# A change to a kernel

A Trainium2 kernel in Tile for eight cores. Each change is traced through the code before it is run; then its result is given, and at the end why.

## The inputs

From the reference program:

~~~python
D_MODEL = 1024
BATCH = 1
SEQ = 2048
DEPTH = 1
EPS = 1e-6
HG_HEADS = 8
HG_DK = 128
HG_DV = 128
HG_KW = HG_HEADS * HG_DK
HG_WIDTH = HG_HEADS * HG_DV
HG_CHUNK = 64
M2_HEADDIM = 64
M2_WIDTH = D_MODEL
M2_HEADS = M2_WIDTH // M2_HEADDIM
M2_GROUPS = 2
M2_STATE = 128
M2_CONV = 4
M2_CHUNK = 128
M2_CONV_DIM = M2_WIDTH + 2 * M2_GROUPS * M2_STATE
MIX_WIDTH = HG_WIDTH + M2_WIDTH
IN_COLS = 2 * HG_KW + 2 * HG_WIDTH + M2_WIDTH + M2_CONV_DIM + M2_HEADS
kernel_name = "hymba_style_hgrn2_mamba2_hybrid"
_first_inputs = setup_float32
_narrow_inputs = setup_float32
~~~

The reference program's inputs, by name, type and shape, before any split over the cores:

~~~text
x: bfloat16 [1, 2048, 1024]
norm_w: bfloat16 [1, 1024]
w_in: bfloat16 [1, 1024, 6672]
hg_lb_logits: bfloat16 [2, 1024]
hg_norm_w: bfloat16 [1, 1024]
m2_conv_w: bfloat16 [1, 4, 1536]
m2_conv_b: bfloat16 [1, 1536]
m2_dt_bias: bfloat16 [1, 16]
m2_a_log: bfloat16 [1, 16]
m2_d_skip: bfloat16 [1, 16]
m2_norm_w: bfloat16 [1, 1024]
w_out: bfloat16 [1, 2048, 1024]
final_norm_w: bfloat16 [1024]
~~~

## The kernel

This version passes the check below. Parts that the changes do not touch are left out, as marked.

~~~python
import numpy as np
import concourse.bass as bass
from concourse import mybir
BF = mybir.dt.bfloat16
F32 = mybir.dt.float32
U16 = mybir.dt.uint16
I32 = mybir.dt.int32
AF = mybir.ActivationFunctionType
OP = mybir.AluOpType
EPS = 1e-6
NP = 4
GROUPS = [list(range(8))]
def input_shard_spec():
    return {}
def kernel(tc, ins, outs):
    nc = tc.nc
    x, w_in, w_out, out = ins["x"], ins["w_in"], ins["w_out"], outs[0]
    import ml_dtypes
    bf = ml_dtypes.bfloat16
    i128 = np.arange(128)
# ... lines 21 to 27 stand in the diff
            if s == t:
                lev[0, s, t] = 1
# ... lines 30 to 38 stand in the diff
        P = lambda n, b: es.enter_context(tc.sbuf_pool(name=n, bufs=b))
        one = P("one", 1)
        p1 = P("p1", 1)
        p2 = P("p2", 2)
        p3 = P("p3", 3)
        psA = es.enter_context(tc.psum_pool(name="psA", bufs=2))
        psL = es.enter_context(tc.psum_pool(name="psL", bufs=1))
        pj = lambda: psA.tile([128, 512], F32, name="pj", tag="pj")
        gen = lambda: psA.tile([128, 512], F32, name="gen", tag="gen")
        acc = lambda: psA.tile([128, 512], F32, name="acc", tag="acc")
        pjb = lambda: psA.tile([128, 1024], BF, name="pjb", tag="pj")
# ... lines 50 to 60 stand in the diff
        ident = cb_t[:, 0:128]
# ... lines 62 to 139 stand in the diff
            y = p2.tile([128, n], F32, name=name + "y", tag=f"rsy{n}")
            yi = y[:].bitcast(I32)
            v.tensor_scalar(yi, a[:].bitcast(I32), 1, None, op0=OP.logical_shift_right)
            v.tensor_scalar(yi, yi, -1.0, 1597463007.0, op0=OP.mult, op1=OP.add)
            v.tensor_scalar(a[:], a[:], -0.5, None, op0=OP.mult)
            u = p2.tile([128, n], F32, name=name + "u", tag=f"rsu{n}")
# ... lines 146 to 163 stand in the diff
            nc.vector.tensor_scalar(xn[0:n], xt, rs[0:n], None, op0=OP.mult)
            pt = genb() if i % 2 else pjb()
# ... lines 166 to 176 stand in the diff
        norm_tr(xs1[0:64, 1, :], 64, [(mine[2][:], 0, 64)], 5)
        with tc.collective(replica_groups=GROUPS, shared_outs=[h[:] for h in hTg], sems=3) as cc:
            for p in range(3):
# ... lines 180 to 185 stand in the diff
        nc.vector.tensor_tensor(mx[:], lg[:, 0:1], lg[:, 1:2], op=OP.max)
        ex = one.tile([128, 2], F32, name="ex")
        nc.vector.tensor_scalar(ex[:], lg[:], mx[:], None, op0=OP.subtract)
        nc.scalar.activation(ex[:], ex[:], AF.Exp)
        sm = one.tile([128, 1], F32, name="sm")
        nc.vector.tensor_tensor(sm[:], ex[:, 0:1], ex[:, 1:2], op=OP.add)
        nc.vector.reciprocal(sm[:], sm[:])
        lbt = one.tile([128, 4], F32, name="lbt")
        nc.vector.tensor_tensor(lbt[:, 0:1], ex[:, 0:1], sm[:], op=OP.mult)
        nc.vector.tensor_tensor(lbt[:, 1:2], ex[:, 1:2], sm[:], op=OP.mult)
        nc.vector.tensor_scalar(lbt[:, 2:3], lbt[:, 1:2], -0.5, None, op0=OP.mult)
        nc.vector.tensor_scalar(lbt[:, 1:2], lbt[:, 1:2], 0.5, None, op0=OP.mult)
        nc.vector.tensor_tensor(lbt[:, 3:4], lbt[:, 0:1], lbt[:, 1:2], op=OP.add)
        hk = one.tile([128, 2], F32, name="hk")
        nc.vector.tensor_scalar(hk[:], lbt[:, 1:3], 0.5, None, op0=OP.mult)
# ... lines 201 to 215 stand in the diff
        nc.vector.memset(H32[:], 0.0)
        att_b = [one.tile([128, 4, 128], BF, name=f"att{i}") for i in range(2)]
        for a in att_b:
            nc.gpsimd.memset(a[:], 0.0)
# ... lines 220 to 223 left out
        st = {"S": S_bf, "H": H_bf, "xr": None}
        def tokmm(p, c, k, o, r):
            if p == 0:
                nc.tensor.matmul(o, lhsT=hT0[:, k, c * 128:(c + 1) * 128], rhs=r, start=(k == 0), stop=(k == 7))
            else:
                for h in range(2):
# ... lines 230 to 261 stand in the diff
                hh = hTg[p - 1]
                rhs = lambda k: hh[:, :, k, :]
            def proj(n):
                ps = pj()
                for k in range(8):
                    nc.tensor.matmul(ps[:], lhsT=W[n][:, k, :], rhs=rhs(k), start=(k == 0), stop=(k == 7))
# ... lines 268 to 315 stand in the diff
                    for j in range(4):
                        sl = slice(32 * j, 32 * j + 32)
                        nc.tensor.matmul(pl(l)[sl, c, :], lhsT=Kt[:, sl, c], rhs=Qt[:, sl, c], start=True, stop=True,
                                         tile_position=(0, 32 * j))
            compact(0, K, q)
            Q = p2.tile([128, 128, 4], BF, name="Q")
            Fb = p1.tile([128, 128, 4], BF, name="Fb")
            nc.vector.tensor_copy(Fb[:], F[:])
            nc.vector.tensor_tensor(Q[:], q[:], Fb[:], op=OP.mult)
# ... lines 325 to 344 stand in the diff
                Tv = Tb[:].rearrange("p (b h) c -> p b h c", h=2)
                Tfv = Tf[:].rearrange("p (b h) c -> p b h c", h=2)
                bc = lambda a: a.unsqueeze(2).to_broadcast([128, nb2, m, 4])
                if nb2 == 1:
                    nc.vector.tensor_tensor(Qv[:, 0, 1], Qv[:, 0, 1], Tv[:, 0, 0].unsqueeze(1).to_broadcast([128, m, 4]), op=OP.mult)
                    nc.vector.tensor_tensor(Kv[:, 0, 0], Kv[:, 0, 0], Tv[:, 0, 1].unsqueeze(1).to_broadcast([128, m, 4]), op=OP.mult)
# ... lines 351 to 353 left out
                else:
                    nc.vector.tensor_tensor(Qv[:, :, 1], Qv[:, :, 1], bc(Tv[:, :, 0]), op=OP.mult)
                    nc.vector.tensor_tensor(Kv[:, :, 0], Kv[:, :, 0], bc(Tv[:, :, 1]), op=OP.mult)
                Tn = p2.tile([128, nb2, 4], F32, name=f"T{l}")
                nc.vector.tensor_tensor(Tn[:], Tfv[:, :, 0], Tfv[:, :, 1], op=OP.mult)
                if nb2 > 1:
                    Tnb = p2.tile([128, nb2, 4], BF, name=f"Tb{l}")
# ... lines 361 to 363 left out
            M = p2.tile([128, 4, 32], BF, name="M")
            nc.vector.tensor_tensor(M[:], pl(0), maskD.unsqueeze(1).to_broadcast([128, 4, 32]), op=OP.mult)
            for l in range(1, 6):
                nc.vector.copy_predicated(M[:], cu_t[:, l * 32:(l + 1) * 32].unsqueeze(1).to_broadcast([128, 4, 32]), pl(l))
            att = att_b[p % 2]
            for j in range(4):
# ... lines 370 to 377 stand in the diff
            for c in range(4):
                nc.tensor.transpose(ktv[:, c, :], K[:, :, c], ident)
            kts = p1.tile([128, 4, 128], BF, name="kts")
            nc.scalar.copy(kts[:], ktv)
            yield
            kv = gen()
# ... lines 384 to 386 left out
            yield
            o = acc()
            ov = o[:].rearrange("p (c t) -> p c t", c=4)
            for c in range(4):
                nc.tensor.matmul(ov[:, c, :], lhsT=v[:, c, :], rhs=att[:, c, :], start=True, stop=False)
                nc.tensor.matmul(ov[:, c, :], lhsT=st["S"][:], rhs=Q[:, :, c], start=False, stop=True)
                nc.vector.scalar_tensor_tensor(S32[:], S32[:], Tf[:, 0, c:c + 1], kvv[:, c, :], op0=OP.mult, op1=OP.add)
                Sn = p3.tile([128, 128], BF, name="S_bf")
                nc.gpsimd.tensor_copy(Sn[:], S32[:])
                st["S"] = Sn
            yield
            sq = p2.tile([128, 512], BF, name="osq")
            nc.scalar.activation(sq[:], o[:], AF.Square)
            og = p2.tile([128, 512], BF, name="og")
            nc.vector.tensor_tensor(og[:], o[:], T["g"][:], op=OP.mult)
            yield
# ... lines 403 to 447 stand in the diff
                sl = slice(c * 128, (c + 1) * 128)
                nc.tensor.matmul(cbp[:, sl], lhsT=BT[:, sl], rhs=CT[:, sl], start=True, stop=True)
            cbm = p1.tile([128, 4, 128], BF, name="cbm")
            nc.vector.tensor_tensor(cbm[:], cbp[:].rearrange("p (c t) -> p c t", c=4), tri.unsqueeze(1).to_broadcast([128, 4, 128]), op=OP.mult)
# ... lines 452 to 487 stand in the diff
                                                   hp[:, c * 128 + h * 64:c * 128 + (h + 1) * 64], op0=OP.mult, op1=OP.add)
# ... lines 489 to 529 stand in the diff
            nc.scalar.activation(jk[:], res[:], AF.Square, accum_out=ss[:])
            fp = gen()
            nc.tensor.matmul(fp[:, 0:1], lhsT=pair_t[:], rhs=ss[:], start=True, stop=True)
            rs = rsqrt(fp[:, 0:1], 1.0 / 1024, EPS, 1, "fin")
            yb = p2.tile([128, 512], BF, name="yb")
            nc.vector.scalar_tensor_tensor(yb[:], res[:], rs[:], fwb[:], op0=OP.mult, op1=OP.mult)
            ya = p1.tile([128, 8, 512], BF, name="ya")
            with tc.collective(replica_groups=GROUPS, shared_outs=[ya[:]], sems=1) as cc:
                cc.remote_dma_broadcast_einops(ya[:], yb[:], remote_sem=cc.sems[0], repeat="R p f -> S p R f")
                cc.wait_inc(cc.sems[0], 16, acquire=[ya[:]])
# ... lines 540 to 559 stand in the diff
~~~

## The check

Each version is built for the chip and then run in the instruction-level simulator with its race detector on. The run must end, and the outputs must be finite and agree with the reference within bounds. A version can fail by a data race, a semaphore race, a deadlock, NaN or inf, wrong values, a read of memory that it has not written, or a refusal by the build. The simulator fills memory that was never written with NaN and refuses most reads of bytes that still belong to an earlier tile. Tile gives a tile its slot at its first write; tiles of one tag take their slots in the order in which the code first writes them, while other ready work may be reordered; a deadlock over slots is found when the kernel is built.

## Change 1, to the kernel above

~~~diff
--- before.py
+++ after.py
@@ -21,7 +21,7 @@
     ident_np = np.eye(128)
     tri_np = (i128[:, None] <= i128[None, :]).astype(np.float32)
     gt_np = (i128[:, None] > i128[None, :]).astype(np.float32)
-    s32 = np.arange(32)
+    pair_np = ((i128[:, None] % 64) == (i128[None, :] % 64)).astype(np.float32)
     lev = np.zeros((6, 32, 32))
     for s in range(32):
         for t in range(s, 32):
@@ -30,9 +30,8 @@
             else:
                 lev[(s ^ t).bit_length(), s, t] = 1
     lev_np = np.tile(lev.transpose(1, 0, 2).reshape(32, 192), (4, 1))
-    cbf = nc.inline_tensor(np.concatenate([ident_np, tri_np, gt_np, lev_np], 1).astype(bf), name="cbf")
+    cbf = nc.inline_tensor(np.concatenate([ident_np, tri_np, gt_np, lev_np, pair_np[:, 0:64]], 1).astype(bf), name="cbf")
     cu = nc.inline_tensor(lev_np.astype(np.uint16), name="cu")
-    pair_np = ((i128[:, None] % 64) == (i128[None, :] % 64)).astype(np.float32)
     cf = nc.inline_tensor(pair_np, name="cf")
     from contextlib import ExitStack
     with ExitStack() as es:
@@ -50,11 +49,13 @@
         genb = lambda: psA.tile([128, 1024], BF, name="genb", tag="gen")
         pid = nc.sync.partition_id()
         pig = nc.gpsimd.partition_id()
+        gid = pid // 4
+        gig = pig // 4
         x0 = one.tile([128, 4, 1024], BF, name="x0")
         xs1 = one.tile([128, 2, 1024], BF, name="xs1")
         for j in range(4):
             nc.sync.dma_start(out=x0[:, j, :], in_=x[0, j * 128:(j + 1) * 128, :])
-        cb_t = one.tile([128, 576], BF, name="cb_t")
+        cb_t = one.tile([128, 640], BF, name="cb_t")
         nc.gpsimd.dma_start(out=cb_t[:], in_=cbf[:, :])
         nwb = one.tile([128, 8], BF, name="nwb")
         nc.gpsimd.dma_start(out=nwb[:], in_=ins["norm_w"][0].rearrange("(k p) -> p k", p=128))
@@ -62,78 +63,56 @@
         tri = cb_t[:, 128:256]
         gtm = cb_t[:, 256:384]
         maskD = cb_t[:, 384:416]
+        pairb = cb_t[:, 576:640]
         wv = w_in[0].rearrange("(k p) c -> p k c", p=128)
-        gid = pid // 4
-        gig = pig // 4
         W = {}
-        wdt = one.tile([128, 8, 2], BF, name="wdt")
-        def loadw(n, o):
-            W[n] = one.tile([128, 8, 128], BF, name="w_" + n)
-            nc.sync.dma_start(out=W[n][:], in_=wv[:, :, bass.ds(o, 128)])
+        def loadw(n, o, w=128, tw=None):
+            W[n] = one.tile([128, 8, tw or w], BF, name="w_" + n)
+            nc.sync.dma_start(out=W[n][:, :, 0:w], in_=wv[:, :, bass.ds(o, w)])
+        bcol = (pid % 2) * 64 + ((pid // 2) % 2) * 256 + gid * 128
+        bcog = (pig % 2) * 64 + ((pig // 2) % 2) * 256 + gig * 128
         loadw("q", pid * 128)
         loadw("f", pid * 128 + 1024)
+        loadw("bc", bcol + 6144, 64)
         for pp in range(2):
             nc.sync.dma_start(out=xs1[pp * 64:(pp + 1) * 64, 0, :], in_=x[0, bass.ds(pid * 64 + (pp + 1) * 512, 64), :])
         nc.sync.dma_start(out=xs1[0:64, 1, :], in_=x[0, bass.ds(pid * 64 + 3 * 512, 64), :])
-        loadw("i", pid * 128 + 2048)
+        loadw("i", pid * 128 + 2048, 128, 130)
+        nc.sync.dma_start(out=W["i"][:, :, 128:130], in_=wv[:, :, bass.ds(pid * 2 + 6656, 2)])
         loadw("xs", pid * 128 + 5120)
-        loadw("B", gid * 128 + 6144)
-        loadw("C", gid * 128 + 6400)
         loadw("g", pid * 128 + 3072)
         loadw("z", pid * 128 + 4096)
-        nc.sync.dma_start(out=wdt[:], in_=wv[:, :, bass.ds(pid * 2 + 6656, 2)])
         lgb = one.tile([128, 2], BF, name="lgb")
         nc.gpsimd.dma_start(out=lgb[:], in_=ins["hg_lb_logits"].rearrange("l c -> c l")[bass.ds(pig * 128, 128), :])
-        cwb = one.tile([128, 3, 4], BF, name="cwb")
-        cbr = one.tile([1, 3, 128], BF, name="cbr")
-        ones5 = one.tile([1, 512], BF, name="ones5")
-        nc.vector.memset(ones5[:], 0.5)
+        cwb = one.tile([128, 2, 4], BF, name="cwb")
+        cbr = one.tile([1, 192], BF, name="cbr")
         cwv = ins["m2_conv_w"][0].rearrange("k c -> c k")
-        for j, o in enumerate([pig * 128, gig * 128 + 1024, gig * 128 + 1280]):
-            nc.gpsimd.dma_start(out=cwb[:, j, 0:4], in_=cwv[bass.ds(o, 128), :])
-            nc.gpsimd.dma_start(out=cbr[:, j, :], in_=ins["m2_conv_b"][0:1, bass.ds(o, 128)])
+        for h in range(2):
+            nc.gpsimd.dma_start(out=cwb[h * 64:(h + 1) * 64, 1, :], in_=cwv[bass.ds(bcog + 1024, 64), :])
+        nc.gpsimd.dma_start(out=cbr[:, 128:192], in_=ins["m2_conv_b"][0:1, bass.ds(bcog + 1024, 64)])
+        nc.gpsimd.dma_start(out=cwb[:, 0, :], in_=cwv[bass.ds(pig * 128, 128), :])
+        nc.gpsimd.dma_start(out=cbr[:, 0:128], in_=ins["m2_conv_b"][0:1, bass.ds(pig * 128, 128)])
         prm = one.tile([128, 3, 2], BF, name="prm")
         for j, nme in enumerate(["m2_dt_bias", "m2_a_log", "m2_d_skip"]):
             nc.gpsimd.dma_start(out=prm[:, j, :], in_=ins[nme][0:1, bass.ds(pig * 2, 2)].to_broadcast([128, 2]))
         cu_t = one.tile([128, 192], U16, name="cu_t")
         nc.gpsimd.dma_start(out=cu_t[:], in_=cu[:, :])
-        mixw_b = one.tile([128, 16], BF, name="mixw_b")
-        nc.gpsimd.dma_start(out=mixw_b[:, 0:8], in_=ins["hg_norm_w"][0].rearrange("(k p) -> p k", p=128))
-        nc.gpsimd.dma_start(out=mixw_b[:, 8:16], in_=ins["m2_norm_w"][0].rearrange("(k p) -> p k", p=128))
-        pair_t = one.tile([128, 128], F32, name="pair_t")
-        nc.sync.dma_start(out=pair_t[:], in_=cf[:, :])
-        fwb = one.tile([128, 512], BF, name="fwb")
-        for h in range(2):
-            nc.sync.dma_start(out=fwb[h * 64:(h + 1) * 64, :],
-                              in_=ins["final_norm_w"][h * 512:(h + 1) * 512].rearrange("(o c) -> o c", o=1).to_broadcast([64, 512]))
-        xown = one.tile([128, NP, 512], BF, name="xown")
-        for p in range(NP):
-            for h in range(2):
-                nc.sync.dma_start(out=xown[h * 64:(h + 1) * 64, p, :],
-                                  in_=x[0, bass.ds(pid * 64 + p * 512, 64), h * 512:(h + 1) * 512])
-        wo = one.tile([128, 16, 1024], BF, name="wo")
-        wov = w_out[0].rearrange("(k p) c -> p k c", p=128)
-        for k in range(0, 16, 2):
-            nc.sync.dma_start(out=wo[:, k:k + 2, :], in_=wov[:, k:k + 2, :])
+        hgwb = one.tile([128, 1], BF, name="hgwb")
+        nc.gpsimd.dma_start(out=hgwb[:], in_=ins["hg_norm_w"].rearrange("o c -> c o")[bass.ds(pig * 128, 128), :])
+        mixw_b = one.tile([128, 8], BF, name="mixw_b")
+        nc.gpsimd.dma_start(out=mixw_b[:], in_=ins["m2_norm_w"][0].rearrange("(k p) -> p k", p=128))
         eps = one.tile([128, 2], F32, name="eps")
         nc.vector.memset(eps[:], EPS)
         warm = one.tile([128, 1], F32, name="warm")
         nc.scalar.activation(warm[:], eps[:, 0:1], AF.Sqrt)
         onesb = one.tile([128, 128], BF, name="onesb")
         nc.vector.memset(onesb[:], 1.0)
-        for n in ("q", "f", "i", "xs", "B", "C", "g", "z"):
-            nc.gpsimd.tensor_tensor(W[n][:], W[n][:], nwb[:].unsqueeze(2).to_broadcast([128, 8, 128]), op=OP.mult)
-        nc.gpsimd.tensor_tensor(wdt[:], wdt[:], nwb[:].unsqueeze(2).to_broadcast([128, 8, 2]), op=OP.mult)
-        mixw = one.tile([128, 16], F32, name="mixw")
-        nc.gpsimd.tensor_copy(mixw[:], mixw_b[:])
-        cw = one.tile([128, 3, 4], F32, name="cw")
-        nc.gpsimd.tensor_copy(cw[:], cwb[:])
-        prf = one.tile([128, 3, 2], F32, name="prf")
-        nc.gpsimd.tensor_copy(prf[:], prm[:])
+        ones5 = one.tile([1, 512], BF, name="ones5")
+        nc.vector.memset(ones5[:], 0.5)
         def rstd0(dst, ss, scale):
             nc.scalar.activation(dst, ss, AF.Sqrt, scale=scale, bias=eps[0:dst.shape[0], 0:1])
             nc.vector.reciprocal(dst, dst)
-        def rsqrt(ss, scale, ep, n, name):
+        def rsqrt(ss, scale, ep, n, name, dt=F32):
             v = nc.vector
             a = p2.tile([128, n], F32, name=name + "a", tag=f"rsa{n}")
             v.tensor_scalar(a[:], ss, scale, ep, op0=OP.mult, op1=OP.add)
@@ -146,18 +125,16 @@
             for _ in range(2):
                 v.tensor_tensor(u[:], y[:], y[:], op=OP.mult)
                 v.tensor_tensor(u[:], u[:], a[:], op=OP.mult)
-                v.scalar_tensor_tensor(y[:], u[:], 1.5, y[:], op0=OP.add, op1=OP.mult)
-            return y
+                o = p2.tile([128, n], dt, name=name + "o", tag=f"rso{n}") if _ == 1 else y
+                v.scalar_tensor_tensor(o[:], u[:], 1.5, y[:], op0=OP.add, op1=OP.mult)
+            return o
         hT0 = one.tile([128, 8, 512], BF, name="hT0")
         mine = [one.tile([128, 8, 64], BF, name=f"mine{p}") for p in range(1, NP)]
         hTg = [one.tile([128, 8, 8, 64], BF, name=f"hTg{p}") for p in range(1, NP)]
         def norm_tr(xt, n, dst, i):
             ss = p3.tile([128, 1], F32, name="ss")
             junk = p1.tile([128, 1024], BF, name=f"junk{i % 2}")
-            if i % 3 == 2:
-                nc.vector.tensor_tensor_reduce(junk[0:n], xt, xt, 1.0, 0.0, OP.mult, OP.add, accum_out=ss[0:n])
-            else:
-                nc.scalar.activation(junk[0:n], xt, AF.Square, accum_out=ss[0:n])
+            nc.scalar.activation(junk[0:n], xt, AF.Square, accum_out=ss[0:n])
             rs = p3.tile([128, 1], F32, name="rs")
             rstd0(rs[0:n], ss[0:n], 1.0 / 1024)
             xn = p2.tile([128, 1024], BF, name="xn")
@@ -166,11 +143,8 @@
             ptv = pt[:].rearrange("p (k t) -> p k t", k=8)
             for k in range(8):
                 nc.tensor.transpose(ptv[:, k, 0:n], xn[0:n, k * 128:(k + 1) * 128], ident[0:n, 0:n])
-            for j, (d, lo, hi) in enumerate(dst):
-                if (i + j) % 2:
-                    nc.scalar.copy(d, ptv[:, :, lo:hi])
-                else:
-                    nc.vector.tensor_copy(d, ptv[:, :, lo:hi])
+            for d, lo, hi in dst:
+                nc.vector.tensor_tensor(d, ptv[:, :, lo:hi], nwb[:].unsqueeze(2).to_broadcast([128, 8, hi - lo]), op=OP.mult)
         for j in range(4):
             norm_tr(x0[:, j, :], 128, [(hT0[:, :, j * 128:(j + 1) * 128], 0, 128)], j)
         norm_tr(xs1[:, 0, :], 128, [(mine[0][:], 0, 64), (mine[1][:], 64, 128)], 4)
@@ -180,6 +154,35 @@
                 cc.remote_dma_broadcast_einops(hTg[p][:], mine[p][:], remote_sem=cc.sems[p], repeat="R p k f -> S p R k f")
             for p in range(3):
                 cc.wait_inc(cc.sems[p], 16, acquire=[hTg[p][:]])
+        wo = one.tile([128, 16, 1024], BF, name="wo")
+        xown = one.tile([128, NP, 512], BF, name="xown")
+        fwb = one.tile([128, 512], BF, name="fwb")
+        pair_t = one.tile([128, 128], F32, name="pair_t")
+        gate = hTg[2][0:1, 7, 7, 63:64]
+        def late_loads():
+            wov = w_out[0].rearrange("(k p) c -> p k c", p=128)
+            for k in range(0, 16, 2):
+                nc.gpsimd.tensor_copy(wo[0:1, k, 0:1], gate)
+                nc.sync.dma_start(out=wo[:, k:k + 2, :], in_=wov[:, k:k + 2, :])
+            for p in range(NP):
+                nc.gpsimd.tensor_copy(xown[0:1, p, 0:1], gate)
+                for h in range(2):
+                    nc.sync.dma_start(out=xown[h * 64:(h + 1) * 64, p, :],
+                                      in_=x[0, bass.ds(pid * 64 + p * 512, 64), h * 512:(h + 1) * 512])
+            nc.sync.dma_start(out=pair_t[:], in_=cf[:, :])
+            for h in range(2):
+                nc.sync.dma_start(out=fwb[h * 64:(h + 1) * 64, :],
+                                  in_=ins["final_norm_w"][h * 512:(h + 1) * 512].rearrange("(o c) -> o c", o=1).to_broadcast([64, 512]))
+            for k in range(8, 16):
+                nc.gpsimd.tensor_scalar(wo[:, k, :], wo[:, k, :], mixw[:, k - 8:k - 7], 1.0, op0=OP.mult, op1=OP.mult)
+        mixw = one.tile([128, 8], F32, name="mixw")
+        nc.gpsimd.tensor_copy(mixw[:], mixw_b[:])
+        hgw = one.tile([128, 1], F32, name="hgw")
+        nc.gpsimd.tensor_scalar(hgw[:], hgwb[:], 0.5, None, op0=OP.mult)
+        cw = one.tile([128, 2, 4], F32, name="cw")
+        nc.gpsimd.tensor_copy(cw[:], cwb[:])
+        prf = one.tile([128, 3, 2], F32, name="prf")
+        nc.gpsimd.tensor_copy(prf[:], prm[:])
         lg = one.tile([128, 2], F32, name="lg")
         nc.vector.tensor_copy(lg[:], lgb[:])
         mx = one.tile([128, 1], F32, name="mx")
@@ -201,15 +204,15 @@
         Aneg = one.tile([128, 2], F32, name="Aneg")
         nc.scalar.activation(Aneg[:], prf[:, 1, :], AF.Exp)
         nc.vector.tensor_scalar(Aneg[:], Aneg[:], -1.0, None, op0=OP.mult)
-        dg = one.tile([128, 13, 128], BF, name="dg")
-        for j in range(3):
-            for k in range(4):
-                nc.gpsimd.tensor_scalar(dg[:, j * 4 + k, :], ident, cw[:, j, k:k + 1], 0.5, op0=OP.mult, op1=OP.mult)
+        dg = one.tile([128, 5, 128], BF, name="dg")
+        dgb = one.tile([128, 4, 64], BF, name="dgb")
+        for k in range(4):
+            nc.gpsimd.tensor_scalar(dgb[:, k, :], pairb, cw[:, 1, k:k + 1], 0.5, op0=OP.mult, op1=OP.mult)
+        for k in range(4):
+            nc.gpsimd.tensor_scalar(dg[:, k, :], ident, cw[:, 0, k:k + 1], 0.5, op0=OP.mult, op1=OP.mult)
         for h in range(2):
             sl = slice(h * 64, (h + 1) * 64)
-            nc.gpsimd.tensor_scalar(dg[sl, 12, :], ident[sl], prf[sl, 2, h:h + 1], 1.0, op0=OP.mult, op1=OP.mult)
-        for k in range(16):
-            nc.gpsimd.tensor_scalar(wo[:, k, :], wo[:, k, :], mixw[:, k:k + 1], 0.5 if k < 8 else 1.0, op0=OP.mult, op1=OP.mult)
+            nc.gpsimd.tensor_scalar(dg[sl, 4, :], ident[sl], prf[sl, 2, h:h + 1], 1.0, op0=OP.mult, op1=OP.mult)
         S32 = one.tile([128, 128], F32, name="S32")
         H32 = one.tile([128, 128], F32, name="H32")
         nc.vector.memset(S32[:], 0.0)
@@ -230,32 +233,37 @@
                     nc.tensor.matmul(o[h * 64:(h + 1) * 64], lhsT=hTg[p - 1][:, 2 * c + h, k, :], rhs=r,
                                      start=(k == 0), stop=(k == 7), tile_position=(0, 64 * h))
         def silu2(dst, src, src2, scale=0.5):
+            n = src2.shape[-1]
             t = p2.tile([128, 512], BF, name="sth")
-            nc.scalar.activation(t[:], src2, AF.Tanh, scale=scale)
-            nc.vector.scalar_tensor_tensor(dst, t[:] if len(dst.shape) == 2 else t[:].rearrange("p (c u) -> p c u", c=4), 1.0, src,
+            nc.scalar.activation(t[:, 0:n], src2, AF.Tanh, scale=scale)
+            nc.vector.scalar_tensor_tensor(dst, t[:, 0:n] if len(dst.shape) == 2 else t[:].rearrange("p (c u) -> p c u", c=4), 1.0, src,
                                            op0=OP.add, op1=OP.mult)
+        vall = one.tile([128, 16, 128], BF, name="vall")
+        dtraw = one.tile([128, 16, 2], F32, name="dtraw")
         dts = one.tile([128, 16, 2], F32, name="dts")
         abf = one.tile([128, 16, 2], BF, name="abf")
         af = one.tile([128, 16, 2], F32, name="af")
+        def iproj(p):
+            for c2 in range(2):
+                ps = pj()
+                pv = ps[:, 0:260].rearrange("p (c n) -> p c n", c=2)
+                for c in range(2):
+                    for k in range(8):
+                        tokmm(p, 2 * c2 + c, k, pv[:, c, :], W["i"][:, k, :])
+                sl = slice(4 * p + 2 * c2, 4 * p + 2 * c2 + 2)
+                nc.scalar.copy(vall[:, sl, :], pv[:, :, 0:128])
+                nc.vector.tensor_tensor(dtraw[:, sl, :], pv[:, :, 128:130], prf[:, 0, :].unsqueeze(1).to_broadcast([128, 2, 2]), op=OP.add)
         def dtblock():
-            ps = gen()
-            pv = ps[:, 0:32].rearrange("p (c h) -> p c h", h=2)
-            for p in range(NP):
-                for c in range(4):
-                    for k in range(8):
-                        tokmm(p, c, k, pv[:, 4 * p + c, :], wdt[:, k, :])
-            raw = one.tile([128, 16, 2], F32, name="dtraw")
-            nc.vector.tensor_tensor(raw[:], pv, prf[:, 0, :].unsqueeze(1).to_broadcast([128, 16, 2]), op=OP.add)
             e = one.tile([128, 16, 2], F32, name="dte")
-            nc.scalar.activation(e[:], raw[:], AF.Abs)
+            nc.scalar.activation(e[:], dtraw[:], AF.Abs)
             nc.scalar.activation(e[:], e[:], AF.Exp, scale=-1.0)
             nc.scalar.activation(e[:], e[:], AF.Ln, bias=1.0)
-            nc.vector.tensor_scalar(raw[:], raw[:], 0.0, None, op0=OP.max)
-            nc.vector.tensor_tensor(dts[:], raw[:], e[:], op=OP.add)
+            nc.scalar.activation(warm[:], eps[:, 0:1], AF.Exp)
+            nc.vector.tensor_scalar(dtraw[:], dtraw[:], 0.0, None, op0=OP.max)
+            nc.vector.tensor_tensor(dts[:], dtraw[:], e[:], op=OP.add)
             nc.vector.tensor_tensor(abf[:], dts[:], Aneg[:].unsqueeze(1).to_broadcast([128, 16, 2]), op=OP.mult)
             nc.vector.tensor_copy(af[:], abf[:])
-        def inproj(p):
-            T = {}
+        def inproj(p, T):
             if p == 0:
                 rhs = lambda k: hT0[:, k, :]
             else:
@@ -268,48 +276,79 @@
                 return ps
             cu_ = lambda ps: ps[:].rearrange("p (c u) -> p c u", c=4)
             uc = lambda t: t[:].rearrange("p u c -> p c u")
-            ps = proj("q")
-            T["q"] = p2.tile([128, 128, 4], BF, name="q")
-            silu2(uc(T["q"]), cu_(ps), ps[:])
-            ps = proj("f")
-            th = p1.tile([128, 128, 4], F32, name="th")
-            nc.scalar.activation(uc(th), cu_(ps), AF.Tanh, scale=0.5)
-            T["K"] = p2.tile([128, 128, 4], BF, name="K")
-            nc.vector.tensor_scalar(T["K"][:], th[:], hk[:, 1:2], hk[:, 0:1], op0=OP.mult, op1=OP.add)
-            T["F"] = p2.tile([128, 128, 4], F32, name="F")
-            nc.vector.tensor_scalar(T["F"][:], th[:], lbt[:, 1:2], lbt[:, 3:4], op0=OP.mult, op1=OP.add)
-            T["v"] = p2.tile([128, 4, 128], BF, name="v")
-            ps = pj()
-            pv = ps[:].rearrange("p (c n) -> p c n", c=4)
-            for c in range(4):
-                for k in range(8):
-                    tokmm(p, c, k, pv[:, c, :], W["i"][:, k, :])
-            nc.scalar.copy(T["v"][:], pv)
-            xr = p2.tile([128, 3, 515], BF, name="xr")
+            xr = p2.tile([128, 2, 515], BF, name="xr")
             if p == 0:
                 nc.gpsimd.memset(xr[:, :, 0:3], 0.0)
             else:
                 nc.gpsimd.tensor_copy(xr[:, :, 0:3], st["xr"][:, :, 512:515])
             st["xr"] = xr
-            for j, n in enumerate(("xs", "B", "C")):
-                ps = proj(n)
-                nc.scalar.copy(xr[:, j, 3:515], ps[:])
-            for j, n in enumerate(("xs", "B", "C")):
+            def pq():
+                ps = proj("q")
+                T["q"] = p2.tile([128, 128, 4], BF, name="q")
+                silu2(uc(T["q"]), cu_(ps), ps[:])
+            def pf():
+                ps = proj("f")
+                th = p1.tile([128, 128, 4], F32, name="th")
+                nc.scalar.activation(uc(th), cu_(ps), AF.Tanh, scale=0.5)
+                T["K"] = p2.tile([128, 128, 4], BF, name="K")
+                nc.vector.tensor_scalar(T["K"][:], th[:], hk[:, 1:2], hk[:, 0:1], op0=OP.mult, op1=OP.add)
+                T["F"] = p2.tile([128, 128, 4], F32, name="F")
+                nc.vector.tensor_scalar(T["F"][:], th[:], lbt[:, 1:2], lbt[:, 3:4], op0=OP.mult, op1=OP.add)
+            def pbc():
                 ps = pj()
                 for k in range(4):
-                    nc.tensor.matmul(ps[:], lhsT=dg[:, j * 4 + k, :], rhs=xr[:, j, k:k + 512], start=(k == 0), stop=False)
-                nc.tensor.matmul(ps[:], lhsT=cbr[:, j, :], rhs=ones5[:], start=False, stop=True)
-                T[n] = p2.tile([128, 512], BF, name="c" + n)
-                silu2(T[n][:], ps[:], ps[:], scale=1.0)
-            for n in ("g", "z"):
+                    for h in range(2):
+                        nc.tensor.matmul(ps[h * 64:(h + 1) * 64, :], lhsT=W["bc"][:, 4 * h + k, :], rhs=rhs(4 * h + k),
+                                         start=(k == 0), stop=(k == 3), tile_position=(0, 64 * h))
+                nc.scalar.copy(xr[:, 1, 3:515], ps[:])
+            def pbc2():
+                ps = pj()
+                for k in range(4):
+                    for h in range(2):
+                        nc.tensor.matmul(ps[h * 64:(h + 1) * 64, 0:256], lhsT=dgb[:, k, :], rhs=xr[:, 1, h * 256 + k:h * 256 + k + 256],
+                                         start=(k == 0), stop=False, tile_position=(0, 64 * h))
+                for h in range(2):
+                    nc.tensor.matmul(ps[h * 64:(h + 1) * 64, 0:256], lhsT=cbr[:, 128:192], rhs=ones5[:, 0:256], start=False, stop=True,
+                                     tile_position=(0, 64 * h))
+                bcm = p2.tile([128, 256], BF, name="bcm")
+                silu2(bcm[:], ps[:, 0:256], ps[:, 0:256], scale=1.0)
+                rec = p1.tile([128, 8, 256], BF, name="rec")
+                with tc.collective(replica_groups=GROUPS, shared_outs=[rec[:]], sems=1) as cc:
+                    cc.remote_dma_broadcast_einops(rec[:], bcm[:], remote_sem=cc.sems[0], repeat="R p f -> S p R f")
+                    cc.wait_inc(cc.sems[0], 16, acquire=[rec[:]])
+                T["BC"] = p2.tile([128, 2, 512], BF, name="BC")
+                rv = rec[:].rearrange("p (g b l) f -> p g b l f", g=2, b=2)
+                for l in range(2):
+                    for h in range(2):
+                        nc.sync.dma_start(out=T["BC"][l * 64:(l + 1) * 64, :, h * 256:(h + 1) * 256].unsqueeze(1),
+                                          in_=rv[h * 64:(h + 1) * 64, bass.ds(gid, 1), :, l, :])
+            def pxs():
+                ps = proj("xs")
+                nc.scalar.copy(xr[:, 0, 3:515], ps[:])
+            def pxs2():
+                ps = pj()
+                for k in range(4):
+                    nc.tensor.matmul(ps[:], lhsT=dg[:, k, :], rhs=xr[:, 0, k:k + 512], start=(k == 0), stop=False)
+                nc.tensor.matmul(ps[:], lhsT=cbr[:, 0:128], rhs=ones5[:], start=False, stop=True)
+                T["xs"] = p2.tile([128, 512], BF, name="cxs")
+                silu2(T["xs"][:], ps[:], ps[:], scale=1.0)
+            def pgz(n):
                 ps = proj(n)
                 T[n] = p2.tile([128, 512], BF, name="s" + n)
                 silu2(T[n][:], ps[:], ps[:])
-            return T
-        def hgrn(p, T, mix):
-            q, K, F, v = T["q"], T["K"], T["F"], T["v"]
+            if p == 0:
+                seq = [pq, pf, pbc, lambda: iproj(0), pbc2, pxs, lambda: pgz("g"), pxs2, lambda: pgz("z")]
+            else:
+                seq = [pbc, pq, pbc2, pf, pxs, lambda: pgz("g"), pxs2, lambda: pgz("z")]
+            for f in seq:
+                f()
+                yield f
+        def hgrn(p, T):
+            q, K, F, v = T["q"], T["K"], T["F"], vall[:, 4 * p:4 * p + 4, :]
             pla = psL.tile([128, 4, 4, 32], F32, name="pla")
-            plb = psL.tile([128, 2, 4, 32], F32, name="plb")
+            plb = psL.tile([128, 4, 4, 32], F32, name="plb")
+            p32 = plb[0:64, 2]
+            p64 = plb[64:128, 2:4].rearrange("p a c t -> p (a c t)").rearrange("p (c t) -> p c t", c=4)
             pl = lambda l: pla[:, l] if l < 4 else plb[:, l - 4]
             def compact(l, Kt, Qt):
                 for c in range(4):
@@ -325,20 +364,17 @@
             Tf, Tb, nb, m = F, Fb, 128, 1
             for l in range(1, 8):
                 yield
-                if l == 6:
-                    atp = gen()
-                    atpv = atp[:].rearrange("p (c t) -> p c t", c=4)
                 if l <= 5:
                     compact(l, K, Q)
                 elif l == 6:
                     for c in range(4):
                         for b in (0, 64):
-                            nc.tensor.matmul(atpv[b:b + 32, c, b + 32:b + 64], lhsT=K[:, b:b + 32, c], rhs=Q[:, b + 32:b + 64, c],
-                                             start=True, stop=True, tile_position=(0, b), skip_group_check=True)
+                            nc.tensor.matmul(p32[b // 2:b // 2 + 32, c, :], lhsT=K[:, b:b + 32, c], rhs=Q[:, b + 32:b + 64, c],
+                                             start=True, stop=True, tile_position=(0, b // 2), skip_group_check=True)
                 else:
                     for c in range(4):
-                        nc.tensor.matmul(atpv[0:64, c, 64:128], lhsT=K[:, 0:64, c], rhs=Q[:, 64:128, c],
-                                         start=True, stop=True, tile_position=(0, 0), skip_group_check=True)
+                        nc.tensor.matmul(p64[:, c, :], lhsT=K[:, 0:64, c], rhs=Q[:, 64:128, c],
+                                         start=True, stop=True, tile_position=(0, 64), skip_group_check=True)
                 nb2 = nb // 2
                 Qv = Q[:].rearrange("p (b h m) c -> p b h m c", h=2, m=m)
                 Kv = K[:].rearrange("p (b h m) c -> p b h m c", h=2, m=m)
@@ -370,8 +406,8 @@
                 sl = slice(32 * j, 32 * j + 32)
                 nc.gpsimd.tensor_copy(att[sl, :, sl], M[sl])
             for b in (0, 64):
-                nc.scalar.copy(att[b:b + 32, :, b + 32:b + 64], atpv[b:b + 32, :, b + 32:b + 64])
-            nc.scalar.copy(att[0:64, :, 64:128], atpv[0:64, :, 64:128])
+                nc.scalar.copy(att[b:b + 32, :, b + 32:b + 64], p32[b // 2:b // 2 + 32])
+            nc.scalar.copy(att[0:64, :, 64:128], p64)
             yield
             kt = genb()
             ktv = kt[:, 0:512].rearrange("p (c k) -> p c k", c=4)
@@ -403,45 +439,69 @@
             ssp = gen()
             for c in range(4):
                 nc.tensor.matmul(ssp[:, c:c + 1], lhsT=sq[:, c * 128:(c + 1) * 128], rhs=onesb[:, 0:1], start=True, stop=True)
-            r = rsqrt(ssp[:, 0:4], 1.0 / 128, EPS, 4, "hg")
-            rbf = p2.tile([128, 4], BF, name="rbf")
-            nc.vector.tensor_copy(rbf[:], r[:])
+            rbf = rsqrt(ssp[:, 0:4], 1.0 / 128, EPS, 4, "hg", BF)
             yield
             rps = gen()
             for c in range(4):
                 nc.tensor.matmul(rps[:, c * 128:(c + 1) * 128], lhsT=rbf[:, c:c + 1].to_broadcast([128, 128]), rhs=ident, start=True, stop=True)
-            nc.vector.tensor_tensor(mix[:, 0, :], rps[:], og[:], op=OP.mult)
-        def mamba(p, T, mix):
-            xsT, BT, CT = T["xs"], T["B"], T["C"]
+            mh = p2.tile([128, 512], BF, name="mh")
+            nc.vector.scalar_tensor_tensor(mh[:], rps[:], hgw[:], og[:], op0=OP.mult, op1=OP.mult)
+            T["rcH"] = exch(mh, "H")
+        def exch(m, n):
+            rc = p2.tile([128, 8, 64], BF, name="rc" + n)
+            with tc.collective(replica_groups=GROUPS, shared_outs=[rc[:]], sems=1) as cc:
+                cc.remote_dma_broadcast_einops(rc[:], m[:].rearrange("p (s t) -> p s t", s=8), remote_sem=cc.sems[0],
+                                               rearrange="R p S t -> S p R t")
+                cc.wait_inc(cc.sems[0], 16, acquire=[rc[:]])
+            return rc
+        def decay(p, T):
             d = dts[:, 4 * p:4 * p + 4, :].rearrange("p c h -> p (c h)")
             a = abf[:, 4 * p:4 * p + 4, :]
             sp = gen()
             a8 = a.rearrange("p c h -> p (c h)")
             nc.tensor.matmul(sp[:, 0:8], lhsT=gtm, rhs=a8, start=True, stop=True)
             nc.tensor.matmul(sp[:, 8:16], lhsT=onesb[:], rhs=a8, start=True, stop=True)
-            dec = p2.tile([128, 16], F32, name="dec")
+            T["dec"] = dec = p2.tile([128, 16], F32, name="dec")
             nc.scalar.activation(dec[:], sp[:, 0:16], AF.Exp)
-            dd = p2.tile([128, 8], F32, name="dd")
+            T["dd"] = dd = p2.tile([128, 8], F32, name="dd")
             nc.vector.tensor_tensor(dd[:], dec[:, 0:8], d, op=OP.mult)
             yield
             sg = p1.tile([128, 2, 4, 128], BF, name="sg")
-            for c in range(4):
-                for h in range(2):
+            for h in range(2):
+                for c in range(4):
                     nc.gpsimd.tensor_scalar(sg[:, h, c, :], gtm, af[:, 4 * p + c, h:h + 1], 1.0, op0=OP.mult, op1=OP.mult)
-            L = p1.tile([128, 2, 512], BF, name="L")
+            T["ecs"] = ecs = p2.tile([128, 2, 512], BF, name="ecs")
+            for h in range(2):
+                ep = gen()
+                for c in range(4):
+                    nc.tensor.matmul(ep[:, c * 128:(c + 1) * 128], lhsT=a[:, c, h:h + 1].to_broadcast([128, 128]), rhs=tri, start=True, stop=True)
+                nc.scalar.activation(ecs[:, h, :], ep[:], AF.Exp)
+            yield
+            T["L"] = L = p2.tile([128, 2, 512], BF, name="L")
             for h in range(2):
                 sps = gen()
                 for c in range(4):
                     nc.tensor.matmul(sps[:, c * 128:(c + 1) * 128], lhsT=sg[:, h, c, :], rhs=tri, start=True, stop=True)
                 nc.scalar.activation(L[:, h, :], sps[:], AF.Exp)
-            yield
-            eps_ = gen()
-            for c in range(4):
-                for h in range(2):
-                    nc.tensor.matmul(eps_[h * 64:(h + 1) * 64, c * 128:(c + 1) * 128], lhsT=a[:, c, h:h + 1].to_broadcast([128, 64]), rhs=tri,
-                                     start=True, stop=True, tile_position=(0, 64 * h))
-            ecs = p1.tile([128, 512], BF, name="ecs")
-            nc.scalar.activation(ecs[:], eps_[:], AF.Exp)
+                yield
+        def mamba(p, T):
+            xsT, BT, CT = T["xs"], T["BC"][:, 0, :], T["BC"][:, 1, :]
+            dec, dd, L, ecs = T["dec"], T["dd"], T["L"], T["ecs"]
+            d = dts[:, 4 * p:4 * p + 4, :].rearrange("p c h -> p (c h)")
+            ve = nc.vector if p == NP - 1 else nc.gpsimd
+            tp = genb()
+            tpv = tp[:].rearrange("p (a c n) -> p a c n", a=2, c=4)
+            for c in range(4):
+                nc.tensor.transpose(tpv[:, 0, c, :], xsT[:, c * 128:(c + 1) * 128], ident)
+            for c in range(4):
+                nc.tensor.transpose(tpv[:, 1, c, :], BT[:, c * 128:(c + 1) * 128], ident)
+            Bt = p2.tile([128, 4, 128], BF, name="Bt")
+            nc.scalar.copy(Bt[:], tpv[:, 1])
+            xv = tpv[:, 0].rearrange("p c (h n) -> p (c h) n", h=2)
+            xe = p1.tile([128, 8, 64], BF, name="xe")
+            nc.vector.tensor_tensor(xe[:], xv, dd[:].unsqueeze(2).to_broadcast([128, 8, 64]), op=OP.mult)
+            xd = p1.tile([128, 8, 64], BF, name="xd")
+            nc.vector.tensor_tensor(xd[:], xv, d.unsqueeze(2).to_broadcast([128, 8, 64]), op=OP.mult)
             yield
             cbp = gen()
             for c in range(4):
@@ -452,36 +512,27 @@
             Wm = p1.tile([128, 2, 512], BF, name="Wm")
             for h in range(2):
                 nc.vector.tensor_tensor(Wm[:, h, :], L[:, h, :], cbm[:].rearrange("p c t -> p (c t)"), op=OP.mult)
-            yield
-            tp = genb()
-            tpv = tp[:].rearrange("p (a c n) -> p a c n", a=2, c=4)
-            for c in range(4):
-                nc.tensor.transpose(tpv[:, 0, c, :], xsT[:, c * 128:(c + 1) * 128], ident)
-            for c in range(4):
-                nc.tensor.transpose(tpv[:, 1, c, :], BT[:, c * 128:(c + 1) * 128], ident)
-            Bt = p2.tile([128, 4, 128], BF, name="Bt")
-            nc.scalar.copy(Bt[:], tpv[:, 1])
-            xv = tpv[:, 0].rearrange("p c (h n) -> p (c h) n", h=2)
-            xd = p1.tile([128, 8, 64], BF, name="xd")
-            nc.vector.tensor_tensor(xd[:], xv, d.unsqueeze(2).to_broadcast([128, 8, 64]), op=OP.mult)
-            xe = p1.tile([128, 8, 64], BF, name="xe")
-            nc.vector.tensor_tensor(xe[:], xv, dd[:].unsqueeze(2).to_broadcast([128, 8, 64]), op=OP.mult)
+            CE = p1.tile([128, 2, 512], BF, name="CE")
+            for h in range(2):
+                ve.tensor_tensor(CE[:, h, :], ecs[:, h, :], CT, op=OP.mult)
             yield
             hp = gen()
             for c in range(4):
                 nc.tensor.matmul(hp[:, c * 128:(c + 1) * 128], lhsT=Bt[:, c, :], rhs=xe[:, 2 * c:2 * c + 2, :].rearrange("p h n -> p (h n)"),
                                  start=True, stop=True)
             yield
-            yd = acc()
-            nc.tensor.matmul(yd[:], lhsT=dg[:, 12, :], rhs=xsT[:], start=True, stop=False, skip_group_check=True)
+            y = acc()
+            nc.tensor.matmul(y[:], lhsT=dg[:, 4, :], rhs=xsT[:], start=True, stop=False, skip_group_check=True)
             for c in range(4):
                 for h in range(2):
-                    nc.tensor.matmul(yd[h * 64:(h + 1) * 64, c * 128:(c + 1) * 128], lhsT=xd[:, 2 * c + h, :],
-                                     rhs=Wm[:, h, c * 128:(c + 1) * 128], start=False, stop=True, tile_position=(0, 64 * h), skip_group_check=True)
-            yield
-            yo = acc()
-            for c in range(4):
-                nc.tensor.matmul(yo[:, c * 128:(c + 1) * 128], lhsT=st["H"][:], rhs=CT[:, c * 128:(c + 1) * 128], start=True, stop=True)
+                    nc.tensor.matmul(y[h * 64:(h + 1) * 64, c * 128:(c + 1) * 128], lhsT=xd[:, 2 * c + h, :],
+                                     rhs=Wm[:, h, c * 128:(c + 1) * 128], start=False, stop=False, tile_position=(0, 64 * h), skip_group_check=True)
+            yield
+            for c in range(4):
+                for h in range(2):
+                    hs = slice(h * 64, (h + 1) * 64)
+                    nc.tensor.matmul(y[hs, c * 128:(c + 1) * 128], lhsT=st["H"][:, hs], rhs=CE[:, h, c * 128:(c + 1) * 128],
+                                     start=False, stop=True, tile_position=(0, 64 * h), skip_group_check=True)
                 for h in range(2):
                     hs = slice(h * 64, (h + 1) * 64)
                     nc.vector.scalar_tensor_tensor(H32[:, hs], H32[:, hs], dec[:, 8 + 2 * c + h:9 + 2 * c + h],
@@ -489,41 +540,36 @@
                 Hn = p3.tile([128, 128], BF, name="H_bf")
                 nc.gpsimd.tensor_copy(Hn[:], H32[:])
                 st["H"] = Hn
-            yield
-            t1 = p1.tile([128, 512], F32, name="t1")
-            nc.vector.tensor_tensor(t1[:], yo[:], ecs[:], op=OP.mult)
-            t2 = p2.tile([128, 512], BF, name="t2")
-            nc.vector.tensor_tensor(t2[:], yd[:], t1[:], op=OP.add)
-            nc.vector.tensor_tensor(mix[:, 1, :], t2[:], T["z"][:], op=OP.mult)
-        def finish(p, mix):
-            rc = p2.tile([128, 8, 2, 64], BF, name="rc")
-            with tc.collective(replica_groups=GROUPS, shared_outs=[rc[:]], sems=1) as cc:
-                cc.remote_dma_broadcast_einops(rc[:], mix[:].rearrange("p k (s t) -> p k s t", s=8), remote_sem=cc.sems[0],
-                                               rearrange="R p k S t -> S p R k t")
-                cc.wait_inc(cc.sems[0], 16, acquire=[rc[:]])
+                if c == 1:
+                    yield
+            yield
+            mm = p2.tile([128, 512], BF, name="mm")
+            nc.vector.tensor_tensor(mm[:], y[:], T["z"][:], op=OP.mult)
+            T["rcM"] = exch(mm, "M")
+        def finish(p, T):
+            rcH, rcM = T["rcH"], T["rcM"]
+            ps = acc()
+            def op(rc, lo):
+                for k in range(8):
+                    for h in range(2):
+                        nc.tensor.matmul(ps[h * 64:(h + 1) * 64, :], lhsT=rc[:, k, :], rhs=wo[:, lo + k, h * 512:(h + 1) * 512],
+                                         start=(lo + k == 0), stop=(lo + k == 15), tile_position=(0, 64 * h))
+            op(rcH, 0)
             yield
             sq = p1.tile([128, 8, 64], BF, name="rsq")
-            nc.vector.tensor_tensor(sq[:], rc[:, :, 1, :], rc[:, :, 1, :], op=OP.mult)
+            nc.vector.tensor_tensor(sq[:], rcM[:], rcM[:], op=OP.mult)
             sp = gen()
             for g in range(2):
                 for k in range(4):
-                    for h in range(2):
-                        nc.tensor.matmul(sp[h * 64:(h + 1) * 64, g:g + 1], lhsT=sq[:, g * 4 + k, :], rhs=onesb[:, 0:1],
-                                         start=(k == 0), stop=(k == 3), tile_position=(0, 64 * h))
-            rr = rsqrt(sp[:, 0:2], 1.0 / 512, 4 * EPS, 2, "m2")
+                    nc.tensor.matmul(sp[:, g * 64:(g + 1) * 64], lhsT=onesb[:], rhs=sq[:, g * 4 + k, :], start=(k == 0), stop=(k == 3))
+            rr = rsqrt(sp[:, 0:128], 1.0 / 512, 4 * EPS, 128, "m2", BF)
+            rn = p1.tile([128, 8, 64], BF, name="rn")
+            nc.vector.tensor_tensor(rn[:].rearrange("p (g k) t -> p g k t", g=2), rcM[:].rearrange("p (g k) t -> p g k t", g=2),
+                                    rr[:].rearrange("p (g t) -> p g t", g=2).unsqueeze(2).to_broadcast([128, 2, 4, 64]), op=OP.mult)
+            yield
+            op(rn, 8)
             res = p2.tile([128, 512], F32, name="res")
-            for i, (lo, hi) in enumerate(((0, 8), (8, 12), (12, 16))):
-                yield
-                ps = acc()
-                for k in range(lo, hi):
-                    l = rc[:, k % 8, k // 8, :]
-                    for h in range(2):
-                        nc.tensor.matmul(ps[h * 64:(h + 1) * 64, :], lhsT=l, rhs=wo[:, k, h * 512:(h + 1) * 512],
-                                         start=(k == lo), stop=(k == hi - 1), tile_position=(0, 64 * h))
-                if i == 0:
-                    nc.vector.tensor_tensor(res[:], ps[:], xown[:, p, :], op=OP.add)
-                else:
-                    nc.vector.scalar_tensor_tensor(res[:], ps[:], rr[:, i - 1:i], res[:], op0=OP.mult, op1=OP.add)
+            nc.vector.tensor_tensor(res[:], ps[:], xown[:, p, :], op=OP.add)
             yield
             ss = p2.tile([128, 1], F32, name="fss")
             jk = p1.tile([128, 512], BF, name="fjk")
@@ -540,20 +586,44 @@
             ov = out[0, p * 512:(p + 1) * 512, :].rearrange("(r t) c -> t r c", r=8)
             for h in range(2):
                 nc.sync.dma_start(out=ov[:, :, h * 512:(h + 1) * 512], in_=ya[h * 64:(h + 1) * 64, :, :])
-        def interleave(*gs):
-            gs = list(gs)
-            while gs:
-                gs = [g for g in gs if next(g, 1) is None]
-        T = inproj(0)
-        dtblock()
-        last = None
+        active = []
+        def bg(n=1):
+            for _ in range(n):
+                for g in list(active):
+                    if next(g, 1) is not None:
+                        active.remove(g)
+        def drain(*gs):
+            while any(g in active for g in gs):
+                bg()
+        def start(g):
+            active.append(g)
+            return g
+        Ts = [dict() for _ in range(NP)]
+        hg = mb = None
         for p in range(NP):
-            mix = p2.tile([128, 2, 512], BF, name="mix")
-            gs = [hgrn(p, T, mix), mamba(p, T, mix)]
-            if last is not None:
-                gs.append(finish(p - 1, last))
-            interleave(*gs)
-            last = mix
-            if p + 1 < NP:
-                T = inproj(p + 1)
-        interleave(finish(NP - 1, last))
+            T = Ts[p]
+            for i, _ in enumerate(inproj(p, T)):
+                if p == 0:
+                    if i == 3:
+                        hg = start(hgrn(p, T))
+                    bg()
+                else:
+                    if i == 3:
+                        drain(hg, mb)
+                        start(finish(p - 1, Ts[p - 1]))
+                        hg = start(hgrn(p, T))
+                        start(decay(p, T))
+                    bg(2)
+            if p == 0:
+                late_loads()
+                for q in range(1, NP):
+                    iproj(q)
+                    bg()
+                dtblock()
+                dc = start(decay(0, T))
+                drain(dc)
+            mb = start(mamba(p, T))
+        drain(hg, mb)
+        start(finish(NP - 1, Ts[NP - 1]))
+        while active:
+            bg()
~~~

### Trace

1. Hunks in order.
- Constants: `pair_np` moves up; `cbf` gains 64 columns.
- Tiles and loads: `cb_t` becomes 640 wide. `W["B"]`, `W["C"]` and `wdt` give way to `W["bc"]` (64 wide) and a 130-wide `W["i"]`. `cwb`, `cbr`, `mixw_b` and the new `hgwb` change shape.
- `rsqrt` gains an output tag `rso{n}`; `norm_tr` applies `nwb`.
- `late_loads` delays `wo`, `xown`, `pair_t`, `fwb`.
- `dg` shrinks to 5 and `dgb` appears.
- `vall` and `dtraw` are filled by `iproj`; `inproj` becomes a generator, with `bcm`, `rec` and `BC` exchanged among cores.
- `hgrn`: `plb` grows to a full bank and holds `p32` and `p64`.
- `exch` makes `rcH`, `rcM`; `decay` is split from `mamba`; `y` accumulates in one bank; `finish` uses `rn`; the driver uses `active`.

2. Constants. The old columns total 128+128+128+192 = 576, so `pairb = cb_t[:, 576:640]` holds the appended block. Closed.

3. Do the B/C pieces land in the right place? `bcol` gives l = pid%2, b = (pid//2)%2, g = pid//4, so R = 4g+2b+l. `rv` splits R as `(g b l)`, the same order. Core 5 has l=1, b=0, g=1: columns 6144+64+128, the upper half of B's group 1. The DMA's out and in are both [64,1,2,256]. Closed.

4. `pbc` puts contraction blocks 0–3 on partitions 0–63 and 4–7 on 64–127. `pbc2` uses `dgb`, whose pair mask adds partition i and i+64. For h=1, k=3 the read is columns 259 to 514, inside 515. The first three columns come from the memset or the previous `xr`. The two column halves use different quadrants, and the Trainium skill (PSUM) makes the zero region bank × written quadrants, so interleaved starts do not clear each other. Closed.

5. PSUM banks: `pj`, `gen`, `acc` at two each make 6; `pla` and `plb` make 8 of 8. `plb` is 4*4*32*4 = 2048 bytes, one bank. `p32` uses columns of index 2 on partitions 0–63 and `p64` indices 2–3 on 64–127, disjoint from `pl(4)` and `pl(5)`. Tile positions (0,0), (0,32), (0,64) match the output starts. Every group there starts and stops in one matmul, so cleared bits cost nothing. Closed.

6. Name order in the driver. For p=0, `hgrn` starts at i=3, after `pq`, `pf`, `iproj(0)`. It reads `T["g"]` after more than ten yields; `pgz("g")` runs at i=6. For p=1, `hgrn` starts at i=3 with two steps per item, and "g" is set at i=5. `mamba` starts after the whole list, with `decay` drained for p=0; for p>0 `decay` gets ten steps for four yields. `finish(p-1)` follows `drain(hg, mb)`, so `rcH` and `rcM` exist. `dtblock` follows `iproj` for 0 to 3, so all 16 columns of `dtraw` are written. Closed.

7. Accumulation in `y`: the first matmul starts the full bank and later ones use `start=False`, ending with `stop=True` per half. `ps` in `finish` starts only at `lo + k == 0` and continues in `op(rn, 8)`. No second start falls in either bank. Operand shapes agree: `CE[:, h, ...]` is [128,128], `st["H"][:, hs]` is [128,64]. `acc` may have three claimants on two slots, but `o`, `y` and the finish bank release through their own chains, none needing a later claimant. Closed.

8. Late loads: the `tensor_copy` from `gate` writes one element that the DMA then overwrites, and Tile orders the write-after-write. The scaling of `wo[:, 8..15]` follows the DMA. `hgw` carries the 0.5 formerly on `wo[:, 0..7]`. Closed.

9. Does SBUF still hold everything? All four pools stay open together, and each tag takes its slots times its size per partition, padded to 32 bytes.
Before, pool `one`: `x0` 8192, `xs1` 4096, `cb_t` 1152, eight weights 16384, `cbr` 768, `ones5` 1024, `cu_t` 384, `pair_t` 512, `fwb` 1024, `xown` 4096, `wo` 32768, `onesb` 256, `hT0` 8192, `mine` 3072, `hTg` 24576, `dg` 3328, states and `att` 3072, dt tiles 576, small ones about 640: about 114112.
`p1`: 30720. `p2`: 32512 × 2 = 65024. `p3`: 576 × 3 = 1728. Total about 211584.

10. The limit: the Trainium skill (SBUF) gives 224 KiB active and about 208 KiB usable after the 16 KiB DMA scratch, 212992 bytes. The old total leaves about 1400 bytes, in keeping with a version that builds.

11. The change in `one`: weights 16416 to 13344 (−3072), `cb_t` +128, `cbr` −384, `hgwb` and `hgw` +64, `dg` with `dgb` 3328 to 1792 (−1536), `vall` +4096. Net −704. Moving `wo` into later code frees nothing, since its tag keeps its own slot.

12. The change in `p1`: `rec` 8*256*2 = 4096, `CE` 2048, `rn` 1024, together +7168; `L` 2048, `ecs` 1024, `t1` 2048 leave, −5120. Net +2048.

13. The change in `p2`, per slot. Added: `bcm` 512, `BC` 2048, `mh` 1024, `mm` 1024, `rcH` and `rcM` 2048, `ecs` 2048, `L` 2048. The `rsqrt` tiles rise by about 1760, because n=128 costs 512*3+256 = 1792. Sum 12512. Removed: `v` 1024, `xr` 1024, `cB` and `cC` 2048, `rbf` 32, `mix` 2048, `t2` 1024, `rc` 2048. Sum 9248. Net 3264 × 2 = +6528.

14. Net growth is −704 + 2048 + 6528 = 7872, against a slack near 1400. The new total is about 219400 bytes, 214.3 KiB, over 208 KiB by some 6 KiB. Could tags share space by lifetime? Without `offset=`, tiles share slots only within a tag, and `es.enter_context` keeps each pool open to the end, so no printed line returns space.

15. Weighing. Data paths, exchange indices, banks and generator order close. The one fault found is space: two slots each of `ecs`, `L`, `BC` and the 128-wide `rsqrt` tiles outweigh the savings in weights and `dg`. It would be met while building, before any run. The remaining doubt is the exact usable limit, which the skill states as approximate. The forecast is a refusal by the build for lack of SBUF.

Verdict before the run: the build refuses it (chance of passing: 34 in 100).

### Result

The version was refused by the build.

~~~text
ValueError: Not enough space for pool "p2" with 69.8125 kb per partition, max_allocated=0 in MemoryType.SB. There was 65.15625 kb per partition left
Pool allocated at kernel.py:44
~~~

## Trying a fix

Steps 13 and 14 found this: `p2` asks 69.8125 kb with 65.15625 left, 4768 bytes short, and `p3` still needs 1728. Startup tags `xn`, `junk0` and `junk1` hold dead space; lending them to `L`, `th` and `CE` frees 8192, above the 6496 needed.

~~~diff
--- before.py
+++ after.py
@@ -289,5 +289,5 @@
             def pf():
                 ps = proj("f")
-                th = p1.tile([128, 128, 4], F32, name="th")
+                th = p1.tile([128, 128, 4], F32, name="th", tag="junk0")
                 nc.scalar.activation(uc(th), cu_(ps), AF.Tanh, scale=0.5)
                 T["K"] = p2.tile([128, 128, 4], BF, name="K")
@@ -478,5 +478,5 @@
                 nc.scalar.activation(ecs[:, h, :], ep[:], AF.Exp)
             yield
-            T["L"] = L = p2.tile([128, 2, 512], BF, name="L")
+            T["L"] = L = p2.tile([128, 2, 512], BF, name="L", tag="xn")
             for h in range(2):
                 sps = gen()
@@ -513,5 +513,5 @@
             for h in range(2):
                 nc.vector.tensor_tensor(Wm[:, h, :], L[:, h, :], cbm[:].rearrange("p c t -> p (c t)"), op=OP.mult)
-            CE = p1.tile([128, 2, 512], BF, name="CE")
+            CE = p1.tile([128, 2, 512], BF, name="CE", tag="junk1")
             for h in range(2):
                 ve.tensor_tensor(CE[:, h, :], ecs[:, h, :], CT, op=OP.mult)
~~~

`p2` falls by 4096 and `p1` by 4096, leaving about 1700 bytes after `p3`. All pairs have 2048 bytes per slot. Every `norm_tr` tile comes first in code order and ends without needing `L`, `th` or `CE`, so no slot cycle arises. The borrowed tiles are fully written before being read. The remaining risk is a fault in the new exchanges or PSUM slot order that the refusal hid. Chance of passing: 76 in 100.

The patched version passed the check.

The pass confirms that 8192 freed bytes suffice and that the three borrowed tags build and run; the patched version was not run on a chip. It cures the shortage and keeps the whole change. The first writes of `L`, `th` and `CE` now wait for the startup tiles in their slots. The tile `x0`, last read by `norm_tr`, is another place to save. No hunk was tested alone.

## Why change 1 failed

The pools `one`, `p1`, `p2` and `p3` stay open together and must fit together, and every tag keeps its `bufs` slots for the whole kernel. The joint limit comes from the message, slots per tag and 32-byte padding from the code and the tile rules. Before the change the same pools fitted with about 1300 bytes to spare, and only that margin protected them.

On a chip. The build refuses this version, so no program exists and nothing reaches a chip.

The trace in hindsight. The forecast was right. Steps 9 to 14 decided it by the correct cause.

Step 9, "32512 × 2 = 65024": the old `p2` is 32480 × 2 = 64960, which makes its total 211520, not "211584".

Step 7, "No second start falls in either bank": in `finish` the matmuls of `h` = 0 and `h` = 1 at `lo + k == 0` both start in the one bank. They write different quadrants, so neither clears the other's bits.

Step 11, "Net −704": `cw` and `mixw` each fall from 64 to 32 bytes, so −768.

Step 14, "Net growth is −704 + 2048 + 6528 = 7872": 7808; the new total is 219328, not "about 219400".

The result settles the doubt about the limit: 66720 bytes were left after `one` and `p1`. The printed `one` and `p1` sum to 146112, so the space comes to 212832, 160 below the 212992 used. The lines left out may account for that; the shortage does not depend on it.

The refused version never ran, so no run of it tested the closures in steps 2 to 8. The patched version touches none of the lines they rest on except the tags of `L`, `th` and `CE`, and it passed, which agrees with them.

To carry over. When a change adds or enlarges tiles in pools that stay open together, sum over every tag of all the pools its slots times the padded size of its largest tile, and hold the sum against the SBUF limit. Savings in single-slot weights count once, while each new `p2` tag counts twice.
